# A change to a kernel

A Trainium2 kernel in raw Bass. Each change is traced through the code before it is run; then its result is given, and at the end why.

## The inputs

From the reference program:

~~~python
D_MODEL = 1024
BATCH = 1
SEQ = 256
DEPTH = 2
NSA_HEADS = 8
NSA_GROUPS = 2
NSA_HPG = NSA_HEADS // NSA_GROUPS
NSA_DK = 64
NSA_DV = 64
CMP_BLOCK = 32
CMP_STRIDE = 16
SLC_BLOCK = 64
N_SELECT = 16
WINDOW = 512
MLA_HEADS = 8
MLA_NOPE = 64
MLA_ROPE = 32
MLA_V = 64
MLA_Q_RANK = 384
MLA_KV_RANK = 256
ROPE_THETA = 10000.0
D_FF = 2816
N_MOD = 9
Q_BLOCK = 128
NORM_EPS = 1e-6
IN_SPLITS = (
    NSA_HEADS * NSA_DK,
    NSA_GROUPS * NSA_DK,
    NSA_GROUPS * NSA_DV,
    NSA_GROUPS * NSA_DK,
    NSA_GROUPS * NSA_DV,
    NSA_GROUPS * NSA_DK,
    NSA_GROUPS * NSA_DV,
    3 * NSA_HEADS,
    MLA_Q_RANK,
    MLA_KV_RANK,
    MLA_ROPE,
    2 * D_MODEL,
)
IN_TOTAL = sum(IN_SPLITS)
N_MIXERS = 2
N_A_LAYERS = (DEPTH + 1) // 2
N_B_LAYERS = DEPTH // 2
RMS_EPS = 1e-6
LRU_WIDTH = D_MODEL
LRU_HEADS = 4
LRU_BLOCK = LRU_WIDTH // LRU_HEADS
CONV_WIDTH = 4
LRU_C = 8.0
RWKV_HEAD = 64
RWKV_HEADS = D_MODEL // RWKV_HEAD
DECAY_LORA = 64
AAA_LORA = 64
GATE_LORA = 128
def setup_inputs(seed=0):
    out = dict(first_inputs(seed))
    for name, value in second_inputs(seed + 1).items():
        if name != "x":
            out[name + "_2"] = value
    return out
def setup_inputs(seed=0):
    import zlib
    import numpy as np
    out = dict(_drawn_inputs(seed))
    spreads = {}
    factors = {'cmpk_pe': 3.374,
     'mla_q_norm': 8.0,
     'mla_kv_norm': 5.332,
     'a_conv_b_2': 2.81,
     'a_gate_b_2': 8.0,
     'b_w1_2': 8.0,
     'b_w2_2': 8.0,
     'b_a0_2': 2.907,
     'b_a1_2': 2.999,
     'b_a2_2': 3.08,
     'b_gn_b_2': 33.685,
     'a_b_in_2': 3.126,
     'b_gn_g_2': 2.667}
    for name, (base, spread) in spreads.items():
        noise = np.random.default_rng([zlib.crc32(name.encode()), seed]).standard_normal(out[name].shape)
        drawn = base * np.exp(spread * noise) if base else spread * noise
        out[name] = __import__('jax').numpy.asarray(drawn.astype(out[name].dtype))
    for name, factor in factors.items():
        out[name] = (out[name] * factor).astype(out[name].dtype)
    return out
~~~

## The kernel

This version passes the check below. Parts that the changes do not touch are left out, as marked.

~~~python
import numpy as np
import concourse.bass as bass
from concourse import mybir
from contextlib import ExitStack
F32 = mybir.dt.float32
F32R = mybir.dt.float32r
ALU = mybir.AluOpType
ACT = mybir.ActivationFunctionType
AX = mybir.AxisListType
P = 128
D = 1024
S = 256
KD = D // P
QT = S // P
# ... lines 15 to 20 left out
HPG = HEADS // GROUPS
DK = 64
CMP_BLOCK, CMP_STRIDE = 32, 16
NCMP = S // CMP_STRIDE - CMP_BLOCK // CMP_STRIDE + 1
NOPE, ROPE = 64, 32
QH = NOPE + ROPE
QRANK, KVRANK = 384, 256
KQ, KKV = QRANK // P, KVRANK // P
# ... lines 29 to 32 left out
TOKW = 2 * 128 + 3 * HEADS + ROPE
LRU_HEADS, LRU_BLOCK = 4, 256
CONV = 4
RH, RN = 16, 64
CH = 64
NCH = S // CH
# ... lines 39 to 43 left out
E_HALF = float(np.exp(-0.5))
HEAP = 112 * 256
# ... lines 46 to 50 left out
LAG = 2
# ... lines 52 to 90 left out
def packed(parts):
    at, n = {}, 0
    for k, w in parts:
        at[k] = (n, n + w)
# ... lines 95 to 102 left out
VEC_COLS = [("b_ada", DEPTH * NMOD * KD), ("final_norm", KD),
# ... lines 104 to 107 left out
VEC_AT, VEC_W = packed(VEC_COLS)
# ... lines 109 to 116 left out
        return self.both[:, i]
    def __iter__(self):
        return iter((self.both[:, 0], self.both[:, 1]))
# ... lines 120 to 126 stand in the diff
        self.counts, self.events, self.sems = {}, {}, {}
        self.fixed = False
        self.taken = 0
# ... lines 130 to 133 left out
    def did(self, name, key, also=(), by=1):
        kind = "bank_filled" if name.endswith("_raw") else SHARED.get(name, name)
        self.counts[kind] = self.counts.get(kind, 0) + by
        for event in ((name, key), *also):
            assert event not in self.events, event
            self.events[event] = (kind, self.counts[kind], self.taken)
        return self.sem(kind), by
    def of(self, name, key):
        if self.seen is None:
            return self.sem("first_writing"), 1
        sem, count, taken = self.seen[(name, key)]
        if (name, key) in self.events:
            taken = self.events[(name, key)][2]
        if not self.fixed:
            self.taken = max(self.taken, taken)
        return self.sem(sem), count
def program(nc, dram, out, seen, stream):
    ctx = ExitStack()
    with ctx:
        led = Ledger(nc, ctx, seen)
        did, of = led.did, led.of
# ... lines 155 to 176 left out
        xn = sb("xn_t", [P, KD, S])
# ... lines 178 to 181 left out
        vecs = sb("vecs", [P, VEC_W])
# ... lines 183 to 190 left out
        w_end = sb("w_end", [P, KD, NCH])
# ... lines 192 to 204 left out
        def parts(name, *starts, n=KD):
# ... lines 206 to 228 left out
        bank = ctx.enter_context(nc.psum_tensor("banks", [P, 8, 512], F32))
# ... lines 230 to 241 left out
        slot = [tall() for _ in range(HEAP // (KD * S))]
        def slots(a, n, off=0):
            return heap[:, a * KD * S + off:a * KD * S + off + n]
# ... lines 245 to 258 left out
        up2 = slots(9, KD * S).rearrange("p (a m t) -> p a m t", m=2, t=S)
        def by_head(i, n=1):
            return slots(i, n * KD * S).rearrange("p (q h m t) -> p q h m t", q=QT, h=RH, m=n)
        ar = slots(1, 2 * KD * S).rearrange("p (m k t) -> p m k t", m=2, k=KD)
        bt, kt_, v_t, g_t, bonus = slot[3:8]
        spare = nc.alloc_sbuf_tensor_at("spare", [P, KD * S], F32, offset=free_at)
# ... lines 265 to 269 left out
        lak, lrk = by_units(spare[:, :]), by_head(5)[:, :, :, 0, :]
        xit, xi, mi = by_head(1)[:, :, :, 0, :], by_head(3)[:, :, :, 0, :], by_head(4)[:, :, :, 0, :]
        yi = by_units(spare[:, :])
        by_chunk = lambda i: slots(i, KD * S).rearrange("p (c k t) -> p c k t", c=NCH, k=KD)
# ... lines 274 to 284 stand in the diff
        def sum_tile(n, what, f):
            if what == SUM_A:
                return (sq if isinstance(n, int) else t_sq)[:, f, :]
            at = min(f, 1) + (f - 1) % 3 * (f > 0)
# ... lines 289 to 307 left out
        def vec(name, i=0, n=1):
            a = VEC_AT[name][0]
            return vecs[:, a + i:a + i + n]
        def ln(i, j):
            return lambda k: vec("ln", (i * 6 + j) * KD + k)
# ... lines 313 to 317 left out
        def cols(b, w=S, at=0):
            return bank[:, b, at:at + w]
# ... lines 320 to 340 left out
        held = {}
# ... lines 342 to 358 left out
        def _(pe):
# ... lines 360 to 389 left out
            def mm(o, w, r, first, last):
                return nc.tensor.matmul(o, w, r, start=first, stop=last)
            def hold(b, n):
                refill(b)
                for _ in range(n):
                    mm(cols(b, P), ident, ident, True, True)
# ... lines 396 to 454 left out
            def spread_two(n, n2):
                for m, which, b in ((n, RSTD, 6), (n2, RSTD_X, 7)):
                    if m is not None:
# ... lines 458 to 460 left out
                        for t in range(QT):
                            mn = mm(cols(b, P, t * P), mix_stat[:, which, t:t + 1].broadcast_to((P, P)), ident,
                                    True, True)
# ... lines 464 to 470 stand in the diff
                for k in range(KD):
                    mn = mm3(cols(b), w, k, [part[:, k, :] for part in x], k == 0, k == KD - 1)
                mn.then_inc(*did(*done, also=used))
                readers[b] = readers_of
                held[done] = b
# ... lines 476 to 504 left out
            def project_all(items, x, ready, ada=None):
                project_first(items[:FIRST], x, ready)
                for n, (name, i, done, readers_of) in enumerate(items[FIRST:]):
                    ada_step(ada, n)
                    project(name, i, x, done, readers_of)
# ... lines 510 to 538 left out
            def ffn(s, l, which, norm, next_norm):
                spread(norm)
                def items(f):
                    return [(which + "_gate", l * KF + f, ("gate_raw", (s, f)), [("gate_up", (s, f))],
                             pair_bank(2 * f)),
                            (which + "_up", l * KF + f, ("up_raw", (s, f)), [("gate_up", (s, f))],
                             pair_bank(2 * f + 1))]
# ... lines 546 to 910 left out
            def mlp(i):
                items = [("m_w_up", i * KF2 + f, ("up2_raw", (i, f)), [("up2", (i, f // 2))], pair_bank(f))
                         for f in range(KF2)]
                project_wide_first(items[:FIRST], xn_hl, ("normed_lower", (i, 4)))
                for name, n, done, readers_of, b in items[FIRST:]:
                    project_wide(name, n, xn_hl, done, readers_of, b)
                mix_sums((i, 4))
                down("m_w_down", i * KF2, hid2_hl, KF2, "hidden2_lower", (i, 2), (i, 5), "mixed")
# ... lines 919 to 936 stand in the diff
                        c = t * RH + 2 * k
# ... lines 938 to 959 stand in the diff
                        b = next_bank()
                        mm(cols(b), w[0:wd, f * P:(f + 1) * P], silu[0:wd, j % 2, :], True, True).then_inc(
# ... lines 962 to 983 stand in the diff
                        refill(b, b + 1)
                        for k in range(KD):
                            mn = nc.tensor.transpose(bank[:, b + k // 4, k % 4 * P:(k % 4 + 1) * P],
# ... lines 987 to 992 stand in the diff
                    for j in range(4):
                        k = 4 * (n % 2) + j
                        for m, src in enumerate((bt, kt_)):
                            for e in range(2):
                                ts = slice(q * P + e * CH, q * P + (e + 1) * CH)
                                for p in range(2):
                                    at = j % 2 * S + m * P
# ... lines 1000 to 1059 left out
                def gain(cs, bs):
# ... lines 1061 to 1146 left out
        def _(dve):
# ... lines 1148 to 1168 left out
                        V.tensor_tensor_reduce(w, w, c_rows[:, :], half, vec("b_ada", i), ALU.mult, ALU.add,
                                               mod[:, i:i + 1]).then_inc(
                            *did("ada_mod", i, also=[("weights_used", n)]))
                led.fixed = False
            def due(name, key):
                event = of(name, key)
                if not starting[0]:
                    work_ahead(ahead(int(led.taken)))
                return event
# ... lines 1178 to 1181 left out
            def lower(dst, k, src, upper, done, also=()):
                dve.wait_ge(*due(*upper))
                V.tensor_tensor(dst[1][:, k, :], src, dst[0][:, k, :].bitcast(F32), ALU.subtract
                                ).then_inc(*did(*done, also=also))
# ... lines 1186 to 1370 left out
            def step(ins, also=()):
                link[0] += 1
                ins.then_inc(*did("dve_chain", link[0], also=also))
                dve.wait_ge(*due("dve_chain", link[0]))
# ... lines 1375 to 1403 left out
            def mixed(s, n, gain):
# ... lines 1405 to 1416 left out
            def branch_rstd(n):
                dve.wait_ge(*due("square_sums", n))
                sums = len(sums_of(n))
                ps = bank[:, 4:6, 0:6].rearrange("p t (m w) -> p w t m", m=2)[:, 0:1 if sums == 1 else 3]
# ... lines 1421 to 1431 left out
            def entered(n, n2, gain, gain2):
# ... lines 1433 to 1438 left out
                for k in range(KD + 2):
                    if k < KD:
                        scaled(k)
                    if k == 0:
                        dve.wait_ge(*due("mixed_n", (n, 0)))
                        V.tensor_tensor(X[:, 0, :], X[:, 0, :], t_out[:, 0, :], ALU.add).then_inc(
                            *did("x_first", (n, 0)))
                    if k >= 2:
                        j = k - 2
                        dve.wait_ge(*due("normed_upper", (n2, j)))
                        V.scalar_tensor_tensor(xn_hl[1][:, j, :], X[:, j, :], gain2(j),
                                               xn_hl[0][:, j, :].bitcast(F32), ALU.mult, ALU.subtract).then_inc(
                            *did("normed_lower", (n2, j)))
            def sum_rstd(n2):
                dve.wait_ge(*due("square_sums", n2))
                step(V.tensor_reduce(stat_of(SUM_X), bank[:, 4:6, 0:4:3], AX.X, ALU.add), [("mix_sums", n2)])
                dve.wait_ge(*due("root", n2))
                step(V.reciprocal(stat_of(RSTD_X), stat_of(ROOT)), [("rstd_x", n2)])
# ... lines 1457 to 1463 stand in the diff
                        *did("mixed_n", (n, k), also=[("rstd_read", n)] if k == KD - 1 else []))
                branch_rstd(n)
                if n2 is not None:
                    dve.wait_ge(*due("rroot", n))
                    step(V.tensor_tensor(stat_of(PART), stat_of(SUM_B), stat_of(RSTD), ALU.mult))
                    if n != 6:
                        step(V.scalar_tensor_tensor(stat_of(PART), stat_of(SUM_C), 2.0, stat_of(PART),
                                                    ALU.mult, ALU.add))
                    step(V.tensor_tensor(stat_of(PART), stat_of(PART), stat_of(RSTD), ALU.mult))
                    if n != 6:
                        step(V.tensor_tensor(stat_of(PART), stat_of(PART), stat_of(SUM_X), ALU.add))
                    step(V.tensor_scalar(stat_of(SUM_X), stat_of(PART), 0.0, None, ALU.max), [("mean_square", n2)])
                    dve.wait_ge(*due("root", n2))
                    ins = V.reciprocal(stat_of(RSTD_X), stat_of(ROOT))
                    if n == 6:
                        step(ins)
                        ins = V.tensor_tensor(stat_of(RSTD_X), stat_of(RSTD_X), stat_of(RSTD), ALU.mult)
                    ins.then_inc(*did("rroot", n2))
                dve.wait_ge(*due("rstd", n))
                early = 0 if n == 6 else KD // 2 if n2 is not None else KD
                for k in range(early):
# ... lines 1485 to 1491 stand in the diff
                            V.scalar_tensor_tensor(xn[:, k, :], X[:, k, :], gain2(k), cols(7), ALU.mult,
                                                   ALU.mult).then_inc(
                                *did("normed2", (n2, k), also=[("rstd_read", n2)] if k == KD - 1 else []))
                            if n != 6 and k + early < KD:
                                scaled(k + early)
# ... lines 1497 to 1503 stand in the diff
                step(V.tensor_scalar(lam[:, 3, :], lam[:, 0, :], -8.0, None, ALU.mult), [("lam", 0)])
                step(V.memset(u_pad[:, :, 0:CONV - 1], 0.0))
                for k in range(KD):
                    V.scalar_tensor_tensor(X[:, k, :], X[:, k, :], vec("final_norm", k), cols(6), ALU.mult,
# ... lines 1508 to 1541 left out
            def cross(i):
                sum_rstd((i, 2))
                for q in range(QT):
                    dve.wait_ge(*due("mem_scores_raw", (i, q)))
                    ps = bank[:, 4 + 2 * q:6 + 2 * q, :].rearrange("p b (j k) -> p (b j) k", k=S)
# ... lines 1547 to 1564 left out
            def mlp(i):
                hi, lo = hid2_hl
                for j in range(KF2 // 2 + 2):
                    if j < KF2 // 2:
                        dve.wait_ge(*due("up2_half", (i, j)))
                        b = pair_bank(2 * j)
                        V.tensor_tensor(up2[:, j % 4], bank[:, b:b + 2, 0:S], up2[:, j % 4], ALU.add).then_inc(
                            *did("up2", (i, j)))
                    if 0 < j <= KF2 // 2:
                        dve.wait_ge(*due("up2", (i, j - 1)))
# ... lines 1575 to 1577 left out
                    if j >= 2:
                        f = 2 * (j - 2)
                        dve.wait_ge(*due("hidden2_upper", (i, j - 2)))
                        V.tensor_tensor(lo[:, f:f + 2, :], up2[:, (j - 2) % 4], hi[:, f:f + 2, :].bitcast(F32),
                                        ALU.subtract).then_inc(
                            *did("hidden2_lower", ((i, 2), f), also=[("hidden2_lower", ((i, 2), f + 1))]))
                sum_rstd((i, 4))
            def pair(b):
                return slice(2 * b, 2 * b + 2), bank[:, b, :].rearrange("p (k t) -> p k t", k=2)
# ... lines 1587 to 1621 stand in the diff
                widen("kk", 0)
                dve.wait_ge(*due("delta_consts_in", 0))
                for k in range(KD):
# ... lines 1625 to 1660 stand in the diff
                        dve.wait_ge(*due("head_spread", (name, b)))
                        ks, ps = pair(b)
                        V.tensor_tensor(out_t[:, ks, :], src[:, ks, :], ps, op).then_inc(
                            *did("head_used", (name, b)))
                dve.wait_ge(*due("head_sums", "mean"))
# ... lines 1666 to 1669 left out
                dve.wait_ge(*due("head_sums", "var"))
                step(V.tensor_scalar(stat[:, 3, :], bank[:, 6, 0:QT * RH], 1.0 / RN, GN_EPS, ALU.mult, ALU.add),
                     [("head_var", 0), ("head_sums_read", "var")])
                dve.wait_ge(*due("head_root", "var"))
# ... lines 1674 to 1676 left out
                for k in range(KD):
                    if k % 2 == 0:
                        dve.wait_ge(*due("head_used", ("var", k // 2)))
# ... lines 1680 to 1686 left out
            def delta_core():
# ... lines 1688 to 1691 left out
                for n in range(4):
                    b = 4 * (1 - n % 2)
                    dve.wait_ge(*due("mats_raw", n))
                    ps = bank[:, b:b + 4, :].rearrange("p (r b) (k m w t) -> p m w r (b k) t", r=2, k=2, m=2, w=2)
                    V.tensor_copy(of_heads(lab, n), ps[:, 0, 0]).then_inc(*did("lab", n))
                    V.tensor_tensor(of_heads(lak, n), ps[:, 1, 0], mask("before"), ALU.mult).then_inc(
                        *did("mats_part", (n, 0)))
# ... lines 1699 to 1731 left out
                V.tensor_tensor(gain_w[:, 1], chunk_bank(1), decay_of(1), ALU.mult).then_inc(*did("gain", 1))
# ... lines 1733 to 1742 left out
                V.tensor_tensor(gain_w[:, 2], chunk_bank(6), decay_of(2), ALU.mult).then_inc(*did("gain", 2))
                for c in (1, 2):
                    b = 2 if c == 1 else 4
                    dve.wait_ge(*due("step_raw", c))
                    ps = bank[:, b:b + 2, 0:S].rearrange("p b (k t) -> p b k t", t=CH)
                    at = lambda x: x.rearrange("p (b k) t -> p b k t", b=2)
# ... lines 1749 to 1760 left out
                for c in range(1, NCH):
# ... lines 1762 to 1765 left out
                    ps = bank[:, b:b + 2, 0:S].rearrange("p b (k t) -> p b k t", t=CH)
                    x = xn[:, :, ts].rearrange("p (b k) t -> p b k t", b=2)
                    V.tensor_tensor(x, ps, x, ALU.add).then_inc(
                        *did("y", c, also=[("y_all", k) for k in range(KD)] * (c == NCH - 1)))
            joined(6, (0, 0), None, lambda k: lam[:, 3, k:k + 1])
            for i in range(DEPTH):
# ... lines 1772 to 1776 left out
                entered((i, 1), (i, 2), ln(i, 1), ln(i, 2))
                cross(i)
                mixed((i, 1), (i, 3), ln(i, 3))
                entered((i, 3), (i, 4), ln(i, 3), ln(i, 4))
# ... lines 1781 to 1787 stand in the diff
        @block.scalar
        def _(act):
# ... lines 1790 to 1792 left out
            def work_ahead(upto):
                led.fixed = True
                for n in range(worked[0], upto):
                    worked[0] = n + 1
                    if kinds[n] == "cut":
# ... lines 1798 to 1801 left out
                        A.activation(w_hi[:, j % SPLITS, :], ring[:, n % RING, :], ACT.Copy).then_inc(
                            *did("weight_upper", j))
                led.fixed = False
            def due(name, key):
                event = of(name, key)
                if not starting[0]:
                    work_ahead(ahead(led.taken))
                return event
            def upper(dst, k, src, ready, done):
                act.wait_ge(*due(*ready))
                A.activation(dst[0][:, k, :], src, ACT.Copy).then_inc(*did(*done))
# ... lines 1813 to 1982 left out
            def evac(raw, key, dst, done, func=ACT.Copy, ps=None, **more):
                act.wait_ge(*due(raw, key))
                A.activation(dst, cols(held[raw, key]) if ps is None else ps, func, **more).then_inc(
                    *did(done, key))
# ... lines 1987 to 1999 left out
            def recurrent(i):
                for f in LRU_ORDER:
                    if f >= KD:
                        evac("lru_in_raw", f, u_pad[:, f - KD, CONV - 1:], "lru_in", ACT.Identity,
                             bias=vec("b_in", f))
# ... lines 2005 to 2011 left out
                for g, dst in ((0, rg), (1, ig)):
                    for f in range(KD):
                        evac("lru_gate_raw", (g, f), dst[:, f, :], "lru_gate", ACT.Sigmoid,
                             bias=vec("gate_b", g * KD + f))
# ... lines 2016 to 2035 left out
            def cross(i):
# ... lines 2037 to 2040 left out
                for q in range(QT):
                    act.wait_ge(*due("mem_neg_max", (i, q)))
                    for h in range(MH):
                        A.activation(sc2[:, q, h, :],
                                     bank[:, 4 + 2 * q + h // 2, (h % 2) * S:(h % 2 + 1) * S], ACT.Exp,
                                     scale=mix_stat[:, RSTD_X, q:q + 1], bias=nmax[:, q, h:h + 1], accum_out=den[:, q, h:h + 1]).then_inc(
# ... lines 2047 to 2057 left out
                for q in range(QT):
                    act.wait_ge(*due("mem_out_raw", (i, q)))
                    A.activation(o2_hl[0][:, :, q * P:(q + 1) * P],
                                 bank[:, 2 * q:2 * q + 2, :].rearrange("p b (f q) -> p (b f) q", f=4),
                                 ACT.Copy).then_inc(*did("mem_out_upper", (i, q)))
                mixed((i, 1), (i, 3), ln(i, 3))
            def mlp(i):
                for j in range(KF2 // 2 + 2):
                    if j < KF2 // 2:
# ... lines 2067 to 2070 left out
                        A.activation(up2[:, j % 4], bank[:, b:b + 2, S:2 * S], ACT.Copy).then_inc(
                            *did("up2_half", (i, j)))
                    if j >= 2:
                        f = 2 * (j - 2)
                        act.wait_ge(*due("hidden2", (i, j - 2)))
                        A.activation(hid2_hl[0][:, f:f + 2, :], up2[:, (j - 2) % 4], ACT.Copy).then_inc(
                            *did("hidden2_upper", (i, j - 2)))
                mix_root((i, 4), SUM_X, "mix_sums")
                mixed((i, 2), (i, 5), ln(i, 5))
# ... lines 2080 to 2116 stand in the diff
                    A.activation(slot[3][:, 2 * b:2 * b + 2, :], xn[:, 2 * b:2 * b + 2, :], ACT.Square
                                 ).then_inc(*did("yc_sqs", b, also=[("yc_sq", 2 * b), ("yc_sq", 2 * b + 1)]))
                act.wait_ge(*due("head_var", 0))
                A.activation(stat[:, 3, :], stat[:, 3, :], ACT.Sqrt).then_inc(*did("head_root", "var"))
# ... lines 2121 to 2124 left out
            def delta_core():
                for m, dst in enumerate((v_tm, a_qv[:, :, :, 0, :], b_rb[:, :, :, 0, :], k_tm)):
                    for q in range(QT):
                        b = 2 * (q % 2)
                        act.wait_ge(*due("tm_raw", (m, q)))
                        A.activation(dst[:, q], bank[:, b:b + 2, :].rearrange("p b (h t) -> p (b h) t", t=CH),
                                     ACT.Copy).then_inc(*did("tm", (m, q)))
# ... lines 2132 to 2183 left out
        def _(pool):
            led.taken = 0
            G = nc.gpsimd
# ... lines 2187 to 2206 left out
            for l in range(DEPTH):
# ... lines 2208 to 2211 left out
                for p2 in range(-1, HEADS // 2):
# ... lines 2213 to 2215 left out
                    G.tensor_tensor(x, x, bcast_mid(const("cos")[rr, :], w), ALU.mult).then_inc(
                        *did("rope_cos", (l, p2)))
                    if p2 == 0:
                        pool.wait_ge(*of("rope_k", l))
                        G.tensor_copy(kh[rr, :, :], bcast_mid(rope_k[rr, :], HEADS)).then_inc(*did("k_mla", l))
                for u in range(NU):
# ... lines 2222 to 2225 left out
                    G.tensor_tensor(s_, s_, bcast(den[:, u % 2, :], w), ALU.mult).then_inc(*did("probs", (l, u)))
                sums(3 * l + 2)
                ffn(3 * l + 2)
                sums(3 * l + 3)
# ... lines 2230 to 2235 stand in the diff
                        pool.wait_ge(*of("lab", n))
                    for n in range(LEVELS):
                        for q in range(QT):
# ... lines 2239 to 2242 left out
                            G.tensor_tensor(mi[:, q], lab[:, q], bcast_mid(lv, RH), ALU.mult).then_inc(
# ... lines 2244 to 2247 left out
                for q in range(QT):
                    pool.wait_ge(*of("mem_rden", (i, q)))
                    G.tensor_tensor(sc2[:, q], sc2[:, q], bcast(den[:, q, :], S), ALU.mult).then_inc(
# ... lines 2251 to 2263 left out
def laid_out(x):
    a = {k: np.asarray(v) for k, v in x.items()}
    L = range(DEPTH)
    cut = np.cumsum([0, 512, 128, 128, 128, 128, 128, 128, 24, QRANK, KVRANK, ROPE, 2 * D])
    q, kc, vc, ks, vs, kw, vw, gn, cq, ckv, kr, gm = (slice(cut[i], cut[i + 1]) for i in range(12))
    pair = np.concatenate([np.arange((g * HPG + j) * DK, (g * HPG + j + 1) * DK)
# ... lines 2270 to 2285 left out
    each = lambda f: np.concatenate([f(l) for l in L])
# ... lines 2287 to 2312 left out
    d["b_w_rkv"] = np.concatenate([tiles(a["b_w_rkv_2"][0][j]) for j in range(3)])
    d["b_w_o"] = tiles(a["b_w_o_2"][0])
    lora = [a[n][0].reshape(KD, P, -1).transpose(1, 0, 2).reshape(P, -1)
            for n in ("b_w1_2", "b_a1_2", "b_g1_2")]
    d["lora1"] = np.stack([np.pad(v, ((0, 0), (0, CW - v.shape[1]))) for v in lora])
    lora = [a[n][0] for n in ("b_w2_2", "b_a2_2", "b_g2_2")]
# ... lines 2319 to 2342 left out
~~~

## The check

Each version is built for the chip and then run in the instruction-level simulator with its race detector on. The run must end, and the outputs must be finite and agree with the reference within bounds. A version can fail by a data race, a semaphore race, a deadlock, NaN or inf, wrong values, a read of memory that it has not written, or a refusal by the build. The simulator fills memory that was never written with NaN and refuses most reads of bytes that still belong to an earlier tile.

## Change 1, to the kernel above

~~~diff
--- before.py
+++ after.py
@@ -120,7 +120,9 @@
 FILLED = ("square_sums", "rstd", "head_sums", "head_spread", "chunk_used")
 SHARED = {"root_part": "root", **{n: "bank_filled" for n in FILLED},
           **{n: "half_copied" for n in ("gate_up_half", "up2_half", "mixed_half")},
-          **{n: "halves_added" for n in ("gate_up", "up2", "mixed")}}
+          **{n: "halves_added" for n in ("gate_up", "up2", "mixed")},
+          "xs_part": "xs_upper", "mu_rest": "gain_product", "k_gain": "lora_out", "k_mixed": "kk",
+          "kk_a": "kk", "exp_before": "exp_plus"}
 class Ledger:
     def __init__(self, nc, ctx, seen):
         self.nc, self.ctx, self.seen = nc, ctx, seen
@@ -274,11 +276,17 @@
         state, carry, gain_w = by_chunk(1), by_chunk(10), by_chunk(11)
         y_read = spare[:, :].rearrange("p (k t) -> p k t", k=KD)
         eh = [slice(0, CH), slice(CH, 2 * CH)]
-        r_t, k_t, kk_t, aa_t, sg_t = slot[8], slot[9], slot[10], slot[11], slot[12]
-        xs_t = [slot[3], slot[4]]
+        r_t, k_t, aa_t, sg_t = slot[8], slot[9], slot[11], slot[12]
+        kk_t = spare[:, :].rearrange("p (k t) -> p k t", k=KD)
+        kk_sq, k_gain = slot[8], slot[3]
+        mu_rest, k_rest = VEC_AT["b_ada"][0], VEC_AT["b_ada"][0] + 6 * KD
+        XS_AT = {3: 0, 4: 1, 1: 0, 0: 1, 5: 0, 2: 1}
+        xs_t = {j: (slot[3], slot[4])[at] for j, at in XS_AT.items()}
+        xx = slot[10]
         xs_hl = [parts(f"shifted_{i}", a * KD * S, b * KD * S) for i, (a, b) in enumerate(((1, 2), (7, 13)))]
-        wide = {n: slots(i, QT * RH * RN) for n, i in (("kk", 7), ("bonus", 1), ("mean", 4), ("var", 5))}
-        rkr_t, exp_plus = slot[2], slot[13]
+        xs_hl = {0: xs_hl[0], 1: xs_hl[1], 2: xs_hl[1]}
+        wide = {n: slots(i, QT * RH * RN) for n, i in (("kk", 5), ("bonus", 11), ("mean", 4), ("var", 5))}
+        rkr_t, exp_plus = xn, slot[10]
         SUM_A, SUM_B, SUM_C, PART, SUM_X, ROOT, RSTD, RSTD_X, RX2, RX4 = range(10)
         def stat_of(i, n=1):
             return mix_stat[:, i:i + n, :] if n > 1 else mix_stat[:, i, :]
@@ -464,7 +472,7 @@
                         all_used()
                         mn.then_inc(*did("rstd", m))
                         readers[b] = [("rstd_read", m)]
-                hold(5, 36 if n2 == (1, 0) else 10)
+                hold(5, 12 if n2 == (1, 0) else 10)
             def project(name, i, x, done, readers_of, b=None):
                 w, *used = cut(name, i)
                 b = next_bank() if b is None else b
@@ -919,18 +927,18 @@
             def head_sums(name, src, ready):
                 refill(6)
                 for k in range(KD):
-                    hold(7, 2 if name in ("kk", "bonus") else 0)
                     pe.wait_ge(*of(ready, k))
                     for t in range(QT):
                         mn = mm(bank[:, 6, t * RH + 2 * k:t * RH + 2 * k + 2],
                                 src[:, k, t * P:(t + 1) * P], const("head_of"), True, True)
                 mn.then_inc(*did("head_sums", name))
                 readers[6] = [("head_sums_read", name)]
-            def head_spread(name, m, wait):
-                hold(7, wait)
+            def head_spread(name, wait=0, at=0):
+                if wait:
+                    hold(7, wait)
                 pe.wait_ge(*of("head_stat", name))
                 for k in range(KD):
-                    b = k // 2
+                    b = at + k // 2
                     if k % 2 == 0:
                         refill(b)
                     for t in range(QT):
@@ -938,22 +946,24 @@
                         mn = mm(cols(b, P, (k % 2) * S + t * P), wide[name][:, c * RN:(c + 2) * RN], ident,
                                 True, True)
                     if k % 2:
-                        mn.then_inc(*did("head_spread", (name, b)))
-                        readers[b] = [("head_used", (name, b))]
+                        mn.then_inc(*did("head_spread", (name, k // 2)))
+                        readers[b] = [("head_used", (name, k // 2))]
             def delta_mixer(i):
-                for j in range(3):
-                    project_all([("b_w_rkv", j * KD + f, ("rkv_raw", (j, f)), [("rkv", (j, f))])
-                                 for f in range(KD)], xs_hl[j % 2], ("xs_lower", j))
-                for j, wd in ((3, RN), (4, RN), (5, P)):
+                def items(j):
+                    return [("b_w_rkv", j * KD + f, ("rkv_raw", (j, f)), [("rkv", (j, f))]) for f in range(KD)]
+                def lora_in(j, wd):
                     w, used = arrived("lora1", j - 3, KD * wd)
                     b = next_bank()
                     for k in range(KD):
+                        if j == 3:
+                            hold(7, 2)
                         pe.wait_ge(*of("xs", (j, k)))
-                        mn = mm(bank[0:wd, b, 0:S], w[:, k * wd:(k + 1) * wd], xs_t[j % 2][:, k, :],
+                        mn = mm(bank[0:wd, b, 0:S], w[:, k * wd:(k + 1) * wd], xs_t[j][:, k, :],
                                 k == 0, k == KD - 1)
                     mn.then_inc(*did("rkv_raw", (j, KD - 1), also=[used]))
                     readers[b] = [("lora", j)]
                     held["rkv_raw", (j, KD - 1)] = b
+                def lora_up(j, wd):
                     w, used = arrived("lora2", j - 3)
                     pe.wait_ge(*of("lora", j))
                     for f in range(KD):
@@ -962,22 +972,34 @@
                             *did("lora_raw", (j, f), also=[used] if f == KD - 1 else []))
                         readers[b] = [("lora_out", (j, f))]
                         held["lora_raw", (j, f)] = b
-                hold(7, 3)
-                head_sums("kk", bt, "kk_sq")
-                head_spread("kk", 0, 9)
-                hold(7, 14)
-                head_sums("bonus", rkr_t, "rkr")
-                head_spread("bonus", 1, 26)
-                hold(7, 20)
-                pe.wait_ge(*of("delta_in", 0))
+                lora_in(3, RN)
+                lora_in(4, RN)
+                lora_up(3, RN)
+                project_all(items(1), xs_hl[1], ("xs_lower", 1))
+                lora_up(4, RN)
+                lora_in(5, P)
+                head_sums("kk", kk_sq, "kk_sq")
+                lora_up(5, P)
+                pe.wait_ge(*of("xs_lower", (0, KD - 1)))
+                for f, (name, n, done, readers_of) in enumerate(items(0)):
+                    project(name, n, xs_hl[0], done, readers_of)
+                    if f == 4:
+                        head_spread("kk", at=4)
+                pe.wait_ge(*of("xs_lower", (2, KD - 1)))
+                for f, (name, n, done, readers_of) in enumerate(items(2)):
+                    project(name, n, xs_hl[2], done, readers_of)
+                    if f == KD - 2:
+                        head_sums("bonus", rkr_t, "rkr")
                 delta_core()
                 head_sums("mean", xn, "y_all")
-                head_spread("mean", 2, 6)
+                head_spread("mean", 6)
                 head_sums("var", slot[3], "yc_sq")
-                head_spread("var", 3, 8)
+                head_spread("var", 8)
                 mem_keys(i)
                 down("b_w_o", 0, xn_hl, KD, "delta_lower", (i, 0), (i, 1), "mixed")
             def delta_core():
+                for k in range(KD):
+                    pe.wait_ge(*of("rkv", (2, k)))
                 for m, src in enumerate((v_t, ar[:, 0], bt, kt_)):
                     for q in range(QT):
                         b = 2 * (q % 2)
@@ -987,6 +1009,9 @@
                                                      src[:, k, q * P:(q + 1) * P], ident)
                         mn.then_inc(*did("tm_raw", (m, q)))
                         readers[b] = readers[b + 1] = [("tm", (m, q))]
+                    if m == 0:
+                        head_spread("bonus", at=4)
+                        pe.wait_ge(*of("delta_in", 0))
                 for n in range(4):
                     q, b = n // 2, 4 * (1 - n % 2)
                     refill(*range(b, b + 4))
@@ -1457,7 +1482,7 @@
                 if n2[1] == 4:
                     step(V.tensor_tensor(stat_of(RX2), stat_of(RSTD_X), stat_of(RSTD_X), ALU.mult))
                     step(V.tensor_tensor(stat_of(RX4), stat_of(RX2), stat_of(RX2), ALU.mult))
-            def joined(n, n2, gain, gain2=None, parts=True):
+            def joined(n, n2, gain, gain2=None, parts=True, each=None):
                 def scaled(k):
                     V.scalar_tensor_tensor(t_out[:, k, :], t_out[:, k, :], gain(k), cols(6), ALU.mult,
                                            ALU.mult).then_inc(
@@ -1485,7 +1510,7 @@
                     scaled(k)
                 if n2 is not None:
                     dve.wait_ge(*due("rstd", n2))
-                    for k in range(KD + 1):
+                    for k in range(KD + (1 if parts else LAG)):
                         if k < KD:
                             if n != 6:
                                 dve.wait_ge(*due("x_added", (n, k)))
@@ -1497,7 +1522,14 @@
                         if k and parts:
                             lower(xn_hl, k - 1, xn[:, k - 1, :], ("normed_upper", (n2, k - 1)),
                                   ("normed_lower", (n2, k - 1)))
+                        if k >= LAG and each:
+                            each(k - LAG)
             def recurrent(i):
+                mu, ka = VEC_AT["mu"][0], VEC_AT["k_a"][0]
+                V.tensor_scalar(vecs[:, mu_rest:mu_rest + 6 * KD], vecs[:, mu:mu + 6 * KD], -1.0, 1.0, ALU.mult,
+                                ALU.add)
+                V.tensor_scalar(vecs[:, k_rest:k_rest + KD], vecs[:, ka:ka + KD], -1.0, 1.0, ALU.mult,
+                                ALU.add).then_inc(*did("mu_rest", 0))
                 dve.wait_ge(*due("lam_ln", 0))
                 step(V.tensor_tensor(lam[:, 0, :], lam[:, 0, :], lam[:, 2, :], ALU.add))
                 step(V.tensor_scalar(lam[:, 2, :], lam[:, 0, :], 8.0, None, ALU.mult))
@@ -1587,35 +1619,36 @@
             def widen(name, m):
                 w = wide[name].rearrange("p (h n) -> p h n", n=RN)
                 step(V.tensor_copy(w, bcast(stat[:, m, :], RN)), [("head_stat", name)])
+            MU = {0: 0, 1: 2, 2: 3, 3: 1, 4: 4, 5: 5}
+            def shifted(j, k):
+                mu, x = vec("mu", MU[j] * KD + k), xs_t[j][:, k, :]
+                if j >= 3:
+                    dve.wait_ge(*due("xs_part", (j, k)))
+                    V.scalar_tensor_tensor(x[:, 1:S], xn[:, k, 0:S - 1], mu, x[:, 1:S], ALU.mult, ALU.add
+                                           ).then_inc(*did("xs", (j, k)))
+                else:
+                    dve.wait_ge(*due("xx_rest", k))
+                    V.scalar_tensor_tensor(x, xx[:, k, :], mu, xn[:, k, :], ALU.mult, ALU.add).then_inc(
+                        *did("xs", (j, k)))
+            def shifted_halves(j):
+                for k in range(KD):
+                    shifted(j, k)
+                    for done in [k - 1] * (k > 0) + [k] * (k == KD - 1):
+                        lower(xs_hl[j], done, xs_t[j][:, done, :], ("xs_upper", (j, done)), ("xs_lower", (j, done)))
             def delta_mixer(i):
-                xx = slot[10]
-                for k in range(KD):
-                    dve.wait_ge(*due("normed2", ((i, 0), k)))
-                    V.tensor_tensor(xx[:, k, 1:S], xn[:, k, 0:S - 1], xn[:, k, 1:S], ALU.subtract).then_inc(
-                        *did("xx_rest", k))
-                    V.tensor_scalar(xx[:, k, 0:1], xn[:, k, 0:1], -1.0, None, ALU.mult).then_inc(
-                        *did("xx", k))
-                for j, mu in enumerate((0, 2, 3, 1, 4, 5)):
-                    if j >= 2:
-                        dve.wait_ge(*due("rkv_raw", (j - 2, KD - 1)))
-                    for k in range(KD):
-                        dve.wait_ge(*due("xx", k))
-                        V.scalar_tensor_tensor(xs_t[j % 2][:, k, :], xx[:, k, :], vec("mu", mu * KD + k),
-                                               xn[:, k, :], ALU.mult, ALU.add).then_inc(*did("xs", (j, k)))
-                        for done in [k - 1] * (k > 0) + [k] * (k == KD - 1) if j < 3 else []:
-                            lower(xs_hl[j % 2], done, xs_t[j % 2][:, done, :], ("xs_upper", (j, done)),
-                                  ("xs_lower", (j, done)))
-                dve.wait_ge(*due("rkv_raw", (5, KD - 1)))
-                for k in range(KD):
-                    dve.wait_ge(*due("rkv", (1, k)))
-                    V.tensor_scalar(kk_t[:, k, :], k_t[:, k, :], vec("k_k", k), None, ALU.mult).then_inc(
-                        *did("kk", k))
-                for k in range(KD):
-                    dve.wait_ge(*due("lora_out", (4, k)))
-                    step(V.tensor_scalar(kt_[:, k, :], aa_t[:, k, :], 1.0, vec("k_a", k), ALU.subtract,
-                                         ALU.mult))
-                    step(V.scalar_tensor_tensor(k_t[:, k, :], kt_[:, k, :], 1.0, k_t[:, k, :], ALU.add,
-                                                ALU.mult))
+                dve.wait_ge(*due("normed2", ((i, 0), KD - 1)))
+                V.tensor_scalar(xx[:, :, 0:1], xn[:, :, 0:1], -1.0, None, ALU.mult).then_inc(*did("xx", 0))
+                for k in range(KD):
+                    shifted(4, k)
+                dve.wait_ge(*due("xx", 0))
+                dve.wait_ge(*due("rkv_raw", (3, KD - 1)))
+                shifted_halves(1)
+                dve.wait_ge(*due("rkv_raw", (4, KD - 1)))
+                shifted_halves(0)
+                for k in range(KD):
+                    shifted(5, k)
+                dve.wait_ge(*due("rkv_raw", (1, KD - 1)))
+                shifted_halves(2)
                 dve.wait_ge(*due("head_root", "kk"))
                 step(V.tensor_scalar(stat[:, 0, :], stat[:, 0, :], 1e-12, None, ALU.max))
                 step(V.reciprocal(stat[:, 0, :], stat[:, 0, :]))
@@ -1625,36 +1658,38 @@
                     dve.wait_ge(*due("lora_out", (3, k)))
                     V.tensor_tensor_scan(xn[:, k, :], const("within"), sg_t[:, k, :], 0.0, ALU.mult,
                                          ALU.add).then_inc(*did("decay_sum", k))
-                dve.wait_ge(*due("decay_sum", KD - 1))
-                step(V.tensor_tensor(sg_t, xn[:, :, :], sg_t, ALU.subtract), [("before_sum", 0)])
                 for b in range(4):
                     dve.wait_ge(*due("head_spread", ("kk", b)))
-                    ks, ps = pair(b)
+                    dve.wait_ge(*due("kk", 2 * b + 1))
+                    ks, ps = pair(4 + b)
+                    ks = slice(2 * b, 2 * b + 2)
                     V.tensor_tensor(kk_t[:, ks, :], kk_t[:, ks, :], ps, ALU.mult).then_inc(
                         *did("head_used", ("kk", b)))
+                dve.wait_ge(*due("exp_plus", 0))
+                dve.wait_ge(*due("before_sum", KD - 1))
                 for k in range(KD):
                     dve.wait_ge(*due("rkv", (0, k)))
+                    dve.wait_ge(*due("k_mixed", k))
                     V.scalar_tensor_tensor(rkr_t[:, k, :], r_t[:, k, :], vec("r_k", k), k_t[:, k, :],
                                            ALU.mult, ALU.mult).then_inc(*did("rkr", k))
-                dve.wait_ge(*due("head_used", ("kk", 3)))
-                step(V.tensor_tensor(aa_t, kk_t, aa_t, ALU.mult))
-                dve.wait_ge(*due("exp_minus", 0))
+                dve.wait_ge(*due("kk_a", 3))
                 step(V.tensor_tensor(bt, aa_t, kt_, ALU.mult), [("b_scaled", 0)])
+                step(V.tensor_tensor(ar[:, 1], r_t, exp_plus, ALU.mult))
+                step(V.tensor_copy(w_end[:, :, :],
+                                   exp_plus.rearrange("p k (c t) -> p k c t", t=CH)[:, :, :, CH - 1]))
                 dve.wait_ge(*due("head_sums", "bonus"))
                 step(V.tensor_copy(stat[:, 1, :], bank[:, 6, 0:QT * RH]), [("head_sums_read", "bonus")])
                 widen("bonus", 1)
+                dve.wait_ge(*due("exp_before", 0))
+                V.scalar_tensor_tensor(ar[:, 0], kk_t, -1.0, sg_t, ALU.mult, ALU.mult).then_inc(*did("ar", 0))
+                dve.wait_ge(*due("ar", 0))
+                dve.wait_ge(*due("k_scaled", 0))
                 for b in range(4):
                     dve.wait_ge(*due("head_spread", ("bonus", b)))
-                    ks, ps = pair(b)
+                    ks, ps = pair(4 + b)
+                    ks = slice(2 * b, 2 * b + 2)
                     V.tensor_tensor(bonus[:, ks, :], v_t[:, ks, :], ps, ALU.mult).then_inc(
-                        *did("head_used", ("bonus", b)))
-                dve.wait_ge(*due("exp_plus", 0))
-                step(V.tensor_tensor(ar[:, 1], r_t, exp_plus, ALU.mult))
-                step(V.tensor_copy(w_end[:, :, :],
-                                   exp_plus.rearrange("p k (c t) -> p k c t", t=CH)[:, :, :, CH - 1]))
-                dve.wait_ge(*due("k_scaled", 0))
-                step(V.scalar_tensor_tensor(ar[:, 0], kk_t, -1.0, sg_t, ALU.mult, ALU.mult),
-                     [("delta_in", 0)])
+                        *did("head_used", ("bonus", b), also=[("delta_in", 0)] * (b == 3)))
                 delta_core()
                 def used(name, m, out_t, src, op):
                     for b in range(4):
@@ -1781,7 +1816,7 @@
                 mlp(i)
                 mixed((i, 2), (i, 5), ln(i, 5))
                 if i + 1 < DEPTH:
-                    joined((i, 5), (i + 1, 0), ln(i, 5), ln(i + 1, 0), False)
+                    joined((i, 5), (i + 1, 0), ln(i, 5), ln(i + 1, 0), False, lambda k: shifted(3, k))
                 else:
                     joined((i, 5), None, ln(i, 5))
             work_ahead(len(kinds))
@@ -2080,37 +2115,58 @@
             def delta_mixer(i):
                 act.dma_start(delta_consts[:, :], dram["delta_consts"]).then_inc(
                     *did("delta_consts_in", 0, by=16))
-                def xs_upper(j):
-                    for k in range(KD):
-                        upper(xs_hl[j % 2], k, xs_t[j % 2][:, k, :], ("xs", (j, k)), ("xs_upper", (j, k)))
-                xs_upper(0)
-                xs_upper(1)
-                for j, dst in enumerate((r_t, k_t, v_t)):
-                    for f in range(KD):
-                        evac("rkv_raw", (j, f), dst[:, f, :], "rkv")
-                    if j == 0:
-                        xs_upper(2)
-                for j, wd, fn, dst, fn2, b in ((3, RN, ACT.Tanh, sg_t, ACT.Sigmoid, "w0"),
-                                               (4, RN, ACT.Copy, aa_t, ACT.Sigmoid, "a0"),
-                                               (5, P, ACT.Sigmoid, g_t, ACT.Copy, None)):
+                def part(j, k):
+                    A.activation(xs_t[j][:, k, :], xn[:, k, :], ACT.Identity,
+                                 scale=vecs[:, mu_rest + {3: 1, 4: 4, 5: 5}[j] * KD + k:][:, 0:1]).then_inc(
+                        *did("xs_part", (j, k)))
+                def xs_upper(j, k):
+                    upper(xs_hl[j], k, xs_t[j][:, k, :], ("xs", (j, k)), ("xs_upper", (j, k)))
+                def lora(j, wd, fn):
                     act.wait_ge(*due("rkv_raw", (j, KD - 1)))
                     if j == 5:
                         act.wait_ge(*due("lora_raw", (3, KD - 1)))
                     A.activation(silu[0:wd, j % 2, :], bank[0:wd, held["rkv_raw", (j, KD - 1)], 0:S],
                                  fn).then_inc(*did("lora", j))
-                    for f in range(KD):
-                        more = {"bias": vec(b, f)} if b else {}
-                        evac("lora_raw", (j, f), dst[:, f, :], "lora_out", fn2, **more)
-                for k in range(KD):
-                    act.wait_ge(*due("kk", k))
-                    A.activation(bt[:, k, :], kk_t[:, k, :], ACT.Square).then_inc(*did("kk_sq", k))
+                act.wait_ge(*due("mu_rest", 0))
+                for j in (3, 4):
+                    for k in range(KD):
+                        act.wait_ge(*due("normed2", ((i, 0), k)))
+                        part(j, k)
+                lora(3, RN, ACT.Tanh)
+                lora(4, RN, ACT.Copy)
+                for k in range(KD):
+                    evac("lora_raw", (3, k), sg_t[:, k, :], "lora_out", ACT.Sigmoid, bias=vec("w0", k))
+                    xs_upper(1, k)
+                for f in range(KD):
+                    act.wait_ge(*due("rkv_raw", (1, f)))
+                    ps = cols(held["rkv_raw", (1, f)])
+                    A.activation(kk_sq[:, f, :], ps, ACT.Square, scale=vec("k_k", f)).then_inc(*did("kk_sq", f))
+                    A.activation(k_t[:, f, :], ps, ACT.Copy).then_inc(*did("rkv", (1, f)))
+                    xs_upper(0, f)
+                    act.wait_ge(*due("xs_lower", (1, f)))
+                    part(5, f)
+                for k in range(KD):
+                    evac("lora_raw", (4, k), aa_t[:, k, :], "lora_out", ACT.Sigmoid, bias=vec("a0", k))
+                    xs_upper(2, k)
+                lora(5, P, ACT.Sigmoid)
                 act.wait_ge(*due("head_sums", "kk"))
                 A.activation(stat[:, 0, :], bank[:, 6, 0:QT * RH], ACT.Sqrt).then_inc(
                     *did("head_root", "kk", also=[("head_sums_read", "kk")]))
-                act.wait_ge(*due("before_sum", 0))
-                A.activation(kt_, xn[:, :, :], ACT.Exp, scale=E_HALF).then_inc(*did("exp_minus", 0))
-                A.activation(exp_plus, xn[:, :, :], ACT.Exp, scale=-E_HALF)
-                A.activation(sg_t, sg_t, ACT.Exp, scale=-E_HALF).then_inc(*did("exp_plus", 0))
+                for k in range(KD):
+                    evac("lora_raw", (5, k), g_t[:, k, :], "lora_out")
+                for f in range(KD):
+                    evac("rkv_raw", (0, f), r_t[:, f, :], "rkv")
+                    A.activation(k_gain[:, f, :], aa_t[:, f, :], ACT.Identity, scale=vec("k_a", f),
+                                 bias=vecs[:, k_rest + f:k_rest + f + 1]).then_inc(*did("k_gain", f))
+                for f in range(KD):
+                    if f == 0:
+                        act.wait_ge(*due("decay_sum", KD - 1))
+                        A.activation(kt_, xn[:, :, :], ACT.Exp, scale=E_HALF).then_inc(*did("exp_minus", 0))
+                        A.activation(exp_plus, xn[:, :, :], ACT.Exp, scale=-E_HALF).then_inc(*did("exp_plus", 0))
+                    elif f == 2:
+                        act.wait_ge(*due("before_sum", KD - 1))
+                        A.activation(sg_t, sg_t, ACT.Exp, scale=-E_HALF).then_inc(*did("exp_before", 0))
+                    evac("rkv_raw", (2, f), v_t[:, f, :], "rkv")
                 delta_core()
                 for b in range(4):
                     act.wait_ge(*due("head_used", ("mean", b)))
@@ -2230,6 +2286,27 @@
             sums("mem")
             for i in range(DEPTH):
                 if i == 1:
+                    for k in range(KD):
+                        pool.wait_ge(*of("normed2", ((i, 0), k)))
+                        G.tensor_tensor(xx[:, k, 1:S], xn[:, k, 0:S - 1], xn[:, k, 1:S], ALU.subtract).then_inc(
+                            *did("xx_rest", k))
+                    for k in range(KD):
+                        pool.wait_ge(*of("rkv", (1, k)))
+                        G.tensor_tensor(kk_t[:, k, :], k_t[:, k, :], vec("k_k", k).broadcast_to((P, S)), ALU.mult).then_inc(
+                            *did("kk", k))
+                    for k in range(KD):
+                        pool.wait_ge(*of("decay_sum", k))
+                        G.tensor_tensor(sg_t[:, k, :], xn[:, k, :], sg_t[:, k, :], ALU.subtract).then_inc(
+                            *did("before_sum", k))
+                        pool.wait_ge(*of("kk", k))
+                        pool.wait_ge(*of("k_gain", k))
+                        G.tensor_tensor(k_t[:, k, :], k_t[:, k, :], k_gain[:, k, :], ALU.mult).then_inc(
+                            *did("k_mixed", k))
+                    for b in range(4):
+                        pool.wait_ge(*of("head_used", ("kk", b)))
+                        ks = slice(2 * b, 2 * b + 2)
+                        G.tensor_tensor(aa_t[:, ks, :], kk_t[:, ks, :], aa_t[:, ks, :], ALU.mult).then_inc(
+                            *did("kk_a", b))
                     pool.wait_ge(*of("b_scaled", 0))
                     G.tensor_tensor(kt_, kt_, k_t, ALU.mult).then_inc(*did("k_scaled", 0))
                     for n in range(4):
~~~

### Trace

1. The hunks, in order.
- `SHARED`: `xs_part`, `mu_rest`, `k_gain`, `k_mixed`, `kk_a`, `exp_before` join existing semaphores.
- Buffers: `kk_t` to `spare`, `kk_sq` slot 8, `k_gain` slot 3, `xx` slot 10, wide "kk" slot 5, wide "bonus" slot 11, `rkr_t` to `xn`, `exp_plus` slot 10. `mu_rest` and `k_rest` lie over 56 `b_ada` columns.
- PE: a shorter `hold(5)`, `head_spread` with a bank offset, and the order lora 3, lora 4, rkv 1, lora 5, rkv 0, rkv 2.
- `delta_core`: `v_t` is transposed before `delta_in`, with the bonus spread in banks 4-7.
- DVE: `joined(..., each)`, the new `shifted`, `rkr`, `bt`, `ar` order.
- ACT: `part`, squares from PSUM, `k_gain`, split exponentials.
- Pool: `xx_rest`, `kk`, `before_sum`, `k_mixed`, `kk_a`.

2. Shared semaphores. In the printed lines `xs_part`/`xs_upper`, `k_gain`/`lora_out` and `exp_before`/`exp_plus` are all ACT. `kk`, `k_mixed` and `kk_a` are all Pool, with counts 1-8, 9-16 and 17-20. Each wait has a unique count from one engine. The producer of `gain_product` is left out; `mu_rest` itself is incremented by DVE.

3. Are the mixes right? `MU` gives j=3 row 1, j=4 row 4, j=5 row 5, and `part` uses the same map. Column 0 becomes `xn*(1-mu)`, as zero history requires. For t=1..255, DVE adds `mu*xn[t-1]`. For j=0,1,2 the full `xx` is used; column 0 is `-xn`, closed by the `xx` wait. `k_gain` is `aa*k_a + (1-k_a)`, equal to the old factor. `k_rest` occupies offsets 48 to 55 after six rows of 8, without overlap. These columns belong to the first 56 biases, and DVE is their printed reader; the schedule of every ada step is left out.

4. Does `each` in `joined` deadlock? The trip count is KD+LAG = 10. At k=2, DVE runs `shifted(3,0)` and waits for `xs_part (3,0)`; ACT needs `mu_rest` and `normed2` for 0. At k=5 it is chunk 3, and at k=9 chunk 7, whose `normed2` came at k=7. DVE never waits ahead of its own production. The ACT wait on `normed2` also covers DVE's read of the `xn` chunk that it just wrote.

5. Slots 3 and 4. `xs_t[1]` takes slot 3 after `rkv_raw (3,7)`, when PE has read `xs_t[3]`. `xs_t[0]` takes slot 4 after `rkv_raw (4,7)`. `part(5,f)` overwrites slot 3 after `xs_lower (1,f)`; ACT's own `xs_upper(1,f)` had to finish for that lower part. `xs_t[2]` overwrites slot 4 after the lower parts of 0. `k_gain[f]` overwrites slot 3 after `rkv_raw (0,f)`, which is behind `lora_in(5)` on PE, and the Trainium skill's TensorE page states that matmuls complete in program order.

6. Slots 7 and 13 are shared by `xs_hl[1]` and `xs_hl[2]`. DVE waits for `rkv_raw (1,7)` before it makes `xs (2,0)`, and ACT's upper half waits on that. PE has finished set 1. Slots 1 and 2 turn from `xs_hl[0]` into `ar` after `rkv (0,7)`. Closed.

7. Slot 8: `kk_sq` is read by `head_sums("kk")`. ACT writes `r_t` only after `rkv_raw (0,f)`, later on PE. Slot 5: wide "kk" is read after item f=4 of set 0; `v_t` is written after `rkv_raw (2,f)`, later again. Slot 11: wide "bonus" overwrites `aa_t` after the `bt` step; Pool's last access is covered by `kk_a 3`, and ACT's reads by Pool's `k_gain` waits.

8. `xn` has most users. The scan overwrites chunk k after DVE has waited for `xs_part (5,k)` and every `xx_rest`. Pool's subtraction and ACT's two exponentials then read it. `rkr_t` overwrites it after `exp_plus 0` and `before_sum 7`. Both reader groups are covered. The later printed `y` writes follow PE's bonus sums.

9. Slot 10: `xx` has its last reads in `shifted_halves(2)`. ACT writes `exp_plus` after `decay_sum 7`, later on DVE with chained waits between. `sg_t`: Pool waits for `decay_sum k` before writing in place, and ACT waits for `before_sum 7` before the exponential. DVE's `ar[:,0]` waits for `exp_before`.

10. Is there a cycle across the long order? PE's rkv 1 needs `xs_lower (1,k)`, whose upper part needs ACT past `lora_raw (3,k)`; PE issued that earlier. ACT's second loop needs `xs (0,f)`, available after `rkv_raw (4,7)`. DVE's set 2 needs `rkv_raw (1,7)`, then ACT's evacuation of `lora_raw (4,k)`. PE issues that before `lora_in(5)`, whose inputs DVE made before set 2. No loop.

11. At set 0, f=4, PE waits for `head_stat kk`. This needs the ACT root, after `head_sums kk`, already issued. DVE's use of the spread waits for `kk 2b+1`, for which Pool needs only `rkv (1,k)`. PE resumes f=5..7, ACT finishes `k_gain`, and Pool completes `k_mixed`. Bonus sums at set 2, f=6 need only those results and ACT's exponentials, issued before the first set-2 evacuation. ACT's wait before the exponential at f=2 is for Pool, not PE. Closed.

12. Banks: the kk and bonus spreads use 4-7, and `pair(4 + b)` reads the same ones while `ks` keeps chunks 2b and 2b+1. Event keys are 0-3 on both sides. `refill` guards old readers. Could `hold(7, 2)` inside `lora_in(3)` hit an accumulating bank 7? That depends on `next_bank`, which is left out. For the old norm in bank 7, `rstd_read` is the registered reader and needs no PE work.

13. `delta_core` transposes `v_t` after all `rkv (2,k)`. Its destination `v_tm` is defined in left-out lines; its four-way layout holds 2048 elements per partition. Slot 13 is dead in the printed lines by then. `bonus` in slot 7 is written after the spread, when set-2 matmuls are done. `delta_in` is raised only after `ar`, `b_scaled` and `k_scaled`, so the other transposes have complete inputs.

14. Pool operands are all SBUF, among them `xn`, `xx`, `kk_t`, `sg_t`, `k_gain`, and a broadcast column of `vecs`. The PSUM square is on ACT, which may read PSUM. The two `rkv_raw (1,f)` reads are both on ACT, and the second raises `rkv`.

15. No printed line gives a fault. The riskiest new access is `rkr_t` over `xn`, closed by `dve.wait_ge(*due("before_sum", KD - 1))` together with the `exp_plus` wait. The remaining risk lies in hidden bank rotation and the place of `v_tm`. The forecast is a pass.

Verdict before the run: it passes the check (chance of passing: 73 in 100).

### Result

The version passed the check.

## Why change 1 passed

A near version deadlocked:

~~~text
DeadlockException: Deadlock detected!
simulate(): machine quiescent with 11 timeline(s) still parked — deadlock:
  Core 0: ACT waits for PE, PE waits for DVE, DVE waits for ACT.
  Core 0: ACT is stuck at I-25949 (Activation, kernel.py:2021): bank_filled (Sem111) is 735 and must be >= 740. PE I-13719 (Matmult, kernel.py:399) would add 1, but comes 4 instructions after I-13715, where PE is stuck; 204 more instructions would add to it.
[cut]
~~~

From that version to this one:

~~~diff
--- before.py
+++ after.py
@@ -1653,5 +1653,4 @@
                 step(V.tensor_scalar(stat[:, 0, :], stat[:, 0, :], 1e-12, None, ALU.max))
                 step(V.reciprocal(stat[:, 0, :], stat[:, 0, :]))
-                dve.wait_ge(*due("k_gain", KD - 1))
                 widen("kk", 0)
                 dve.wait_ge(*due("delta_consts_in", 0))
~~~

The easiest place to break was the kk spread placed inside set 0. After item `f == 4`, PE enters `head_spread("kk", at=4)` and stops at `pe.wait_ge(*of("head_stat", name))`. DVE raises that event in `widen("kk", 0)`. ACT produces `k_gain` only behind `evac("rkv_raw", (0, f), ...)`, so chunks 5 to 7 need PE past the spread.

The near version made DVE wait for `k_gain` of `KD - 1` before the widening, which closes the ring. Its message fits: `bank_filled` stands at 735 and ACT needs 740. That is four spread increments plus item 5, since `head_spread` is in `FILLED`. The first increment, I-13719, comes 4 instructions after the stuck I-13715.

In the passing version the last wait for another engine before the widening is for `head_root`, which ACT raises before the `k_gain` loop; the earlier DVE waits on ACT are for work ahead of that loop too, and the wait for the constants DMA comes after the widening. The removed wait protected nothing that needed it there. Wide "kk" is slot 5, `k_gain` is slot 3. Before DVE overwrites slot 3 as `bt`, `dve.wait_ge(*due("kk_a", 3))` follows Pool's reads, and the `k_mixed` waits also cover them. The deciding rule, that a queue cannot pass its own wait, comes from the code and the message.

The trace in hindsight. The forecast was right. Step 11 decided it: it followed PE's stop at set 0, `f=4`, to the ACT root already reachable, and then let items 5 to 7 and `k_gain` follow. Steps 5 and 8 close the buffer reuse around it. Step 3 left the ada schedule open, step 12 left the bank rotation open, and step 13 guessed the place of `v_tm`; all rested on left-out lines. The pass shows no fault there in the simulator and settles nothing about the chip.

To carry over. When a spread or other wait is moved between the items of a projection, check that the event it needs does not depend, through another engine's evacuation loop, on items the PE issues after that wait.
